# A change to a kernel

A Trainium2 kernel in raw Bass. Each change is traced through the code before it is run; then its result is given, and at the end why.

## The inputs

From the reference program:

~~~python
D_MODEL = 1024
BATCH = 1
SEQ = 1024
DEPTH = 1
GRID_W = 64
CTX_LEN = 256
MIX_DIM = D_MODEL
ATT_DIM = MIX_DIM // 2
CONV_DIM = MIX_DIM - ATT_DIM
HEAD_DIM = 64
N_HEADS = ATT_DIM // HEAD_DIM
NA_ROWS = 8
NA_COLS = 16
CONV_WIDTH = 31
D_FF = 4 * D_MODEL
IN_PROJ_DIM = 3 * ATT_DIM + 2 * CONV_DIM
N_MOD = 6
ROPE_BASE = 10000.0
EPS = 1e-6
MEM_LEN = 256
N_HEADS_MLA = 8
QK_NOPE_DIM = 64
QK_ROPE_DIM = 32
QK_HEAD_DIM = QK_NOPE_DIM + QK_ROPE_DIM
V_HEAD_DIM = 64
Q_LORA_RANK = 3 * D_MODEL // 8
KV_LORA_RANK = D_MODEL // 4
MLA_WIDTH = N_HEADS_MLA * V_HEAD_DIM
CONV_WIDTH_2 = D_MODEL // 2
CONV_K = 3
N_HEADS_MEM = 4
MEM_HEAD_DIM = 128
MEM_WIDTH = N_HEADS_MEM * MEM_HEAD_DIM
N_BRANCH = 3
Q_BLOCK = 128
IN_SIZES = (Q_LORA_RANK, KV_LORA_RANK, QK_ROPE_DIM,
            CONV_WIDTH_2, CONV_WIDTH_2, CONV_WIDTH_2,
            MEM_WIDTH,
            MLA_WIDTH, CONV_WIDTH_2, MEM_WIDTH,
            N_BRANCH * D_MODEL)
IN_WIDTH = sum(IN_SIZES)
def setup_inputs(seed=0):
    out = dict(first_inputs(seed))
    for name, value in second_inputs(seed + 1).items():
        if name != "x":
            out[name + "_2"] = value
    return out
def setup_inputs(seed=0):
    import zlib
    import numpy as np
    out = dict(_drawn_inputs(seed))
    spreads = {}
    factors = {'ctx': 2.682,
     'norm1_g': 8.0,
     'norm2_g': 5.147,
     'dw_bias': 8.0,
     'conv_ln_g': 8.0,
     'conv_ln_b': 8.0,
     'rpb': 6.693,
     'b_gate_2': 4.6,
     'q_norm_g_2': 8.0,
     'kv_norm_g_2': 7.921,
     'q_head_g_2': 8.0,
     'k_head_g_2': 8.0,
     'mem_norm_g_2': 8.0,
     'mem_q_g_2': 8.0,
     'mem_k_g_2': 8.0,
     'conv_b_2': 6.959}
    for name, (base, spread) in spreads.items():
        noise = np.random.default_rng([zlib.crc32(name.encode()), seed]).standard_normal(out[name].shape)
        drawn = base * np.exp(spread * noise) if base else spread * noise
        out[name] = __import__('jax').numpy.asarray(drawn.astype(out[name].dtype))
    for name, factor in factors.items():
        out[name] = (out[name] * factor).astype(out[name].dtype)
    return out
~~~

## The kernel

This version passes the check below. Parts that the changes do not touch are left out, as marked.

~~~python
import collections
import itertools
from contextlib import ExitStack
import numpy as np
import concourse.bass as bass
from concourse import mybir
F32 = mybir.dt.float32
F32R = mybir.dt.float32r
I32 = mybir.dt.int32
ALU = mybir.AluOpType
ACT = mybir.ActivationFunctionType
AX = mybir.AxisListType.X
P = 128
T = 1024
# ... lines 15 to 18 left out
CTX = 256
# ... lines 20 to 22 left out
HEADS = 8
HD = 64
NA_R, NA_C = 8, 16
# ... lines 26 to 28 left out
K_ROWS, K_COLS = 12, 32
# ... lines 30 to 34 left out
NOPE = 64
# ... lines 36 to 71 left out
SHARED = {tag: (kind, stages[:i]) for kind, stages in KINDS.items() for i, (tag, _) in enumerate(stages)}
# ... lines 73 to 76 left out
def build(nc, x_t, ctx_t, mem_t, w_ada, w_ada_late, units, small, rope_c, rope_s, na_bias, positions, out, x_spill,
          rs_spill, v_spill):
    def sbuf_map():
        at = (nc.sbuf_base + 63) // 64 * 64
        return at, at + 43 * 1024 + 512
    base, arena = sbuf_map()
    def fixed(name, shape, offset, dt=F32):
        return nc.alloc_sbuf_tensor_at(name, [P, *shape], dt, offset=base + offset)
    def place(name, shape, kib, dt=F32):
        return nc.alloc_sbuf_tensor_at(name, [P, *shape], dt, offset=arena + int(kib * 1024))
    KIB = 1024
# ... lines 88 to 90 left out
    tmp = fixed("tmp", [4, T], 24 * KIB)
    ident = fixed("ident", [P], 40 * KIB)
    ones = fixed("ones", [P], 40 * KIB + 512)
# ... lines 94 to 96 left out
    def sp_(name, n=1, k=0):
        return par[:, SMALL[name] + k:SMALL[name] + k + n]
# ... lines 99 to 102 left out
    eps_col = der[:, 107:108]
# ... lines 104 to 156 left out
    k_h = place("k_h", [HEADS, T], 64)
# ... lines 158 to 164 left out
    k_turned = place("k_turned", [T], 92)
# ... lines 166 to 201 left out
    aux = nc.alloc_psum_tensor("aux", [P, T], F32)
# ... lines 203 to 205 left out
    def sem(name):
        tag, _, what = name.partition("_")
        if tag in SHARED:
            name = f"{SHARED[tag][0]}_{what}"
        if name not in sems:
            sems[name] = nc.alloc_semaphore(name)
        return sems[name]
    def reach(e, name, value):
        tag, _, what = name.partition("_")
        if tag in SHARED:
            kind, before = SHARED[tag]
            value = value + sum(COUNTS.get(f"{t}_{what}", n) for t, n in before)
        e.wait_ge(sem(name), value)
# ... lines 219 to 228 left out
        def add(self, name, n=1):
# ... lines 230 to 237 left out
        pe.matmul(dst, wh, xh, start=first, stop=False)
        pe.matmul(dst, wh, xl, start=False, stop=False)
        return pe.matmul(dst, wl, xh, start=False, stop=last)
# ... lines 241 to 292 left out
    def project_tokens(pe, use, xh, xl, nk, tiles, cols, rhs):
        r = use % 2
        wait_region(pe, use)
        for i, t in enumerate(tiles):
# ... lines 297 to 303 left out
    QTR = T // 4
    assert QTR == CTX
    def packed_sums(pe, dst, src, rows=P):
        for q in range(4):
            last = pe.matmul(dst[32 * q:32 * q + 32], ones[0:rows, 0:32], src[:, q * QTR:(q + 1) * QTR], start=True, stop=True)
        return last
    def spread(pe, dst, packed):
        for q in range(4):
            pick = ident[:, 32 * q:32 * q + 1].broadcast_to([P, P])
            last = pe.matmul(dst[:, q * QTR:(q + 1) * QTR], pick, packed, start=True, stop=True)
        return last
    def column_sums(pe, tag, src, nk, width, rows=P, ready=None):
        for k in range(nk):
            reach(pe, f"{tag}_sq", k + 1)
            for lo in range(0, width, HALF):
                n = min(HALF, width - lo)
                last = pe.matmul(aux[0:rows, lo:lo + n], ones[0:rows, 0:rows], src(k)[:, lo:lo + n],
# ... lines 321 to 334 left out
    def rms_act(e, ch, tag, src, nk, width, n, scale_from_ready=None, tmp=tmp, rs=3, root=True):
# ... lines 336 to 342 left out
        if root:
            root_act(e, tag, tmp[:, rs, 0:width], aux[:, 0:width], n, eps_col)
    def root_act(e, tag, dst, src, n, eps):
        e.activation(dst, src, ACT.Sqrt, scale=1.0 / n, bias=eps).then_inc(sem(f"{tag}_root"), 1)
    def inverse_dve(e, tag, k, root):
        reach(e, f"{tag}_root", k)
        e.reciprocal(root, root).then_inc(sem(f"{tag}_rs"), 1)
        reach(e, f"{tag}_rs", k)
    def rms_pe(e, tag, nk, width, tmp=tmp):
        column_sums(e, tag, lambda k: tmp[:, k % 2], nk, width)
    def rms_dve(e, ch, tag, width, tmp=tmp, rs=3):
        inverse_dve(e, tag, 1, tmp[:, rs, 0:width])
    def norm_act(e, ch, tag, nk, width, hi, scale, bias, func=ACT.Identity, tmp=tmp):
# ... lines 356 to 361 left out
    def norm_dve(e, ch, tag, nk, width, src, hi, lo, tmp=tmp, rs=None):
# ... lines 363 to 366 left out
        for k in range(nk):
            if k >= 2:
                reach(e, f"{tag}_lo", k - 1)
            e.tensor_tensor(tmp[:, k % 2, 0:width], src(k), (tmp[:, 3] if rs is None else rs)[:, 0:width], ALU.mult)\
# ... lines 371 to 404 left out
    def ada_mod_dve(e, ch, g):
# ... lines 406 to 408 left out
        bias = sp_("b_ada", 16).rearrange("p (s k) -> p s k", s=2)[:, :, 2 * g:2 * g + 2].unsqueeze(3).broadcast_to([P, 2, 2, 2])
        e.tensor_tensor(made, turned, bias, ALU.add).then_inc(sem("ada_mod"), 1)
        reach(e, "ada_mod", g + 1)
        gain = sp_("norm1", 2, 2 * g).unsqueeze(2).broadcast_to([P, 2, 2])
        ch(e.scalar_tensor_tensor(out=der[:, 64:80].rearrange("p (two k) -> p k two", two=2)[:, 2 * g:2 * g + 2],
                                  in0=two_streams(8 + 2 * g, 2), scalar=1.0, in1=gain, op0=ALU.add, op1=ALU.mult))
    def first_sums_pe(e):
        for k in range(KD):
            reach(e, "r1_sq", k + 1)
            for q in range(4):
                last = e.matmul(aux[32 * q:32 * q + 32, 0:QTR], ones[:, 0:32], tmp[:, k % 2, q * QTR:(q + 1) * QTR],
# ... lines 420 to 427 left out
    def first_norm_dve(e, ch):
# ... lines 429 to 431 left out
        inverse_dve(e, "r1", 1, tmp[:, 3, 0:QTR])
# ... lines 433 to 435 left out
        for k in range(KD):
            if k >= 2:
                reach(e, "n1_lo", k - 1)
            e.tensor_tensor(tmp[:, k % 2], x_sb[:, k], aux[:], ALU.mult).then_inc(sem("n1_nm"), 1)
# ... lines 440 to 445 left out
    def first_pair_pe(e, pos):
# ... lines 447 to 463 left out
        spread(e, aux[:], tmp[:, 3, 0:QTR]).then_inc(sem("r1_spread"), 1)
# ... lines 465 to 475 left out
    def first_act(e):
        root_act(e, "r1", tmp[:, 3, 0:QTR], aux[:, 0:QTR], D, eps_col)
# ... lines 478 to 486 left out
    def constants_dve(e, ch):
        ch(e.memset(eps_col, EPS))
# ... lines 489 to 492 left out
        ch(e.tensor_scalar(qh_s, sp_("qh"), QK ** -0.5, None, ALU.mult))
        ch(e.tensor_tensor(both_g, sp_("final", 8), sp_("norm_2", 8), ALU.mult))
        ch(e.tensor_scalar(mq_s, sp_("mq"), P ** -0.5, None, ALU.mult))
# ... lines 496 to 513 left out
    def late_end_dve(e, ch):
        reach(e, "late_tr", 1)
        turned = late_turned.rearrange("p (n two) -> p n two", two=2)
        ch(e.tensor_tensor(mod_x[:, 16:16 + N_LATE], turned[:, :, 0], sp_("b_ada", N_LATE, 16), ALU.add))
        ch(e.scalar_tensor_tensor(out=a2, in0=mod_x[:, 32:40], scalar=1.0, in1=sp_("norm2", 8), op0=ALU.add, op1=ALU.mult))
    SWAP = [(i + 16) % 32 for i in range(32)]
    def proj1_pe(e, pos):
# ... lines 521 to 531 left out
        def turn_v(j):
# ... lines 533 to 536 left out
            for t in range(TT):
                e.transpose(aux[:, t * P:(t + 1) * P], tmp[:, 2 + j % 2, t * P:(t + 1) * P], ident[:])
# ... lines 539 to 563 left out
    def proj1_act(e, pos, ch):
        def v_out_act(j):
            reach(e, "v_tr", j + 1)
            if j >= 2:
                reach(e, f"v_spill{j % 2}", 16)
            copy(e, v_out[:, j % 2], aux[:].rearrange("p (t c) -> p t c", c=P)).then_inc(sem("v_turned"), 1)
            reach(e, "v_turned", j + 1)
            e.dma_start(v_spill[j].rearrange("(t p) c -> p t c", p=P), v_out[:, j % 2]).then_inc(sem(f"v_spill{j % 2}"), 16)
# ... lines 572 to 666 left out
    class Attention:
        def __init__(self, tag, heads, nkeys, bufs, score, v_of, store, bias=None, extra=None, beside_pe=None, beside_dve=None,
# ... lines 669 to 671 left out
            self.tag, self.n, self.nkeys, self.nkt = tag, heads * TT, nkeys, nkeys // P
# ... lines 673 to 677 left out
        def pe(self, e, pos):
# ... lines 679 to 683 left out
            def turn(i):
# ... lines 685 to 689 left out
                for b in range(self.nkt):
                    last = e.transpose(aux[:, b * P:(b + 1) * P], self.prob[:, i % 2, b * P:(b + 1) * P], ident[:])
# ... lines 692 to 711 left out
        def act(self, e, pos, ch):
# ... lines 713 to 725 left out
            def move(i):
# ... lines 727 to 729 left out
                copy(e, self.prob_t[:, i % 2, 0:self.split], aux[:, 0:self.split * P].rearrange("p (b k) -> p b k", k=P))\
# ... lines 731 to 738 left out
        def dve(self, e, pos, ch):
# ... lines 740 to 757 left out
            def move(i):
                if self.nkt > self.split:
# ... lines 760 to 762 left out
                    e.tensor_copy(self.prob_t[:, i % 2, self.split:self.nkt],
                                  aux[:, self.split * P:self.nkt * P].rearrange("p (b k) -> p b k", k=P))\
# ... lines 765 to 785 left out
    NA_N = HEADS // 2 * TT
    def na_pe(e, pos):
        assert pos.use % 2 == 0
        def scores(i):
# ... lines 790 to 796 left out
            rows = [slice(0, 64), slice(64, 128)]
# ... lines 798 to 802 left out
            for s in range(2):
                e.matmul(region[:, s, 0:CTX], q_t[rows[s], j, q], k_ctx[rows[s], j], start=True, stop=True)
            for lo, n in ((0, 8), (8, 4)):
                for s in range(2):
                    at = CTX + lo * K_COLS
                    last = e.matmul(region[:, s, at:at + n * K_COLS].rearrange("p (r c) -> p r c", c=K_COLS),
                                    q_rot[j][rows[s], q], keys[rows[s], lo:lo + n], start=True, stop=True)
                    if lo:
                        last.then_inc(sem("na_scored"), 1)
        def turn(i):
            p = na_prob[:, i % 3]
            for s in range(2):
# ... lines 815 to 817 left out
                for b in range(4):
                    last = e.transpose(aux[:, s * HALF + b * P:s * HALF + (b + 1) * P], p[:, s, b * P:(b + 1) * P], ident[:])
# ... lines 820 to 858 left out
    def na_act(e, pos, ch):
# ... lines 860 to 864 left out
        def move(i, s):
# ... lines 866 to 868 left out
            copy(e, na_prob_t[:, i % 2, s, 0:4], aux[:, s * HALF:(s + 1) * HALF].rearrange("p (b k) -> p b k", k=P))\
# ... lines 870 to 954 left out
    def v_pair_load(e, j, cs):
        first = FIRST_COL[cs]
        for r in range(4):
            src = v_spill[j].rearrange("(g r c) f -> r c g f", r=4, c=W_GRID)[r, first:first + K_COLS]
# ... lines 959 to 968 left out
    def conv_tap(e, ch, n):
        j, k = divmod(n, TAPS)
        src, w = glu[:, j, k:k + T], sp_("dww", 1, j * TAPS + k)
        if k == 0:
            ch(e.tensor_scalar(conv[:, j], src, w, sp_("dwb", 1, j), ALU.mult, ALU.add))
# ... lines 974 to 984 left out
    def ln_mean_pe(e):
        reach(e, "conv_sum", 3)
        for lo in (0, HALF):
            last = e.matmul(region[:, 0, lo:lo + HALF], ones[:], conv_sum[:, lo:lo + HALF], start=True, stop=True)
        last.then_inc(sem("ln_sum"), 1)
    def ln_variance_pe(e):
        for j in range(4):
            reach(e, "ln_sq", j + 1)
            for q in range(4):
                last = e.matmul(aux[32 * q:32 * q + 32, 0:QTR], ones[:, 0:32], tmp_b[:, j, q * QTR:(q + 1) * QTR],
# ... lines 995 to 1007 left out
    def ln_dve(e, pos, ch):
        inverse_dve(e, "lnv", 1, ln_scale[:])
        reach(e, "ln_spread", 1)
        norm_dve(e, ch, "lnn", 4, T, lambda k: conv[:, k], mixc_hi, mixc_lo, tmp_b, pv_flat)
    def ln_act(e, pos, ch):
# ... lines 1013 to 1017 left out
        e.dma_start(pos_i[RR], positions.partition_broadcast(P - NOPE)).then_inc(sem("pos_ld"), 16)
        reach(e, "ln_sqmm", 1)
        root_act(e, "lnv", ln_scale[:], aux[:, 0:QTR], 512, eps_col)
        norm_act(e, ch, "lnn", 4, T, mixc_hi, lambda k: sp_("ln_g", 1, k), lambda k: sp_("ln_b", 1, k), ACT.Silu, tmp_b)
    class Joined:
        def __init__(self, a, b):
            self.parts = a, b
        def __getitem__(self, at):
            rows, k, cols = at
            return self.parts[k // 4][rows, k % 4, cols]
# ... lines 1028 to 1060 left out
    def r2_sums_pe(e, h):
        reach(e, "r2_acc", 6)
        reach(e, "r2_sq", 8 + h)
        for q in range(4):
            t = slice(h * HALF + q * P, h * HALF + (q + 1) * P)
            rows = slice(32 * q, 32 * q + 32)
            e.matmul(aux[rows, h * HALF:h * HALF + P], ones[:, 0:32], tmp[:, 2, t], start=True, stop=False)
            last = e.matmul(aux[rows, h * HALF:h * HALF + P], ones[:, 0:32], tmp[:, 1, t], start=False, stop=True)
# ... lines 1069 to 1075 left out
    def out1_dve(e, pos, ch):
# ... lines 1077 to 1107 left out
        def inverse(h):
            inverse_dve(e, "r2", h + 1, tmp[:, 3, h * P:(h + 1) * P])
# ... lines 1110 to 1131 left out
    table_spill = [v_spill[n, 0:HALF].rearrange("(p a) c -> p (a c)", p=P - NOPE) for n in (1, 2)]
    def sine_act(e, which):
        dst = (sine_at, angle[0])[which]
        reach(e, "angle", which + 1)
        e.activation(dst[RR], angle[2][RR], ACT.Sin).then_inc(sem("table"), 1)
        reach(e, "table", which + 1)
        e.dma_start(table_spill[which], dst[RR]).then_inc(sem("pos_ld"), 16)
    def out1_act(e, pos, ch):
# ... lines 1140 to 1156 left out
        def root(h):
            reach(e, "r2_sqmm", h + 1)
            root_act(e, "r2", tmp[:, 3, h * P:(h + 1) * P], aux[:, h * HALF:h * HALF + P], D, eps_col)
# ... lines 1160 to 1177 left out
    def angle_dve(e, ch, step):
        base, turns, rest = (x[RR] for x in angle)
        c1 = 6.28125
        c2 = float(np.float32(np.round((TWO_PI - c1) * 2 ** 21) / 2 ** 21))
# ... lines 1182 to 1185 left out
        if step == 0:
            reach(e, "pos_ld", 16)
            ch(e.tensor_copy(base, pos_i[RR]))
        elif step == 1:
            ch(e.tensor_scalar(base, base, par[RR, SMALL["invf"]:SMALL["invf"] + 1], None, ALU.mult))
        elif n == 0:
            ch(e.tensor_scalar(turns, base, 1.0 / TWO_PI, quarter, ALU.mult, ALU.add))
        elif n == 1:
            ch(e.tensor_scalar(turns, turns, magic, magic, ALU.add, ALU.subtract))
        elif n == 2:
# ... lines 1196 to 1198 left out
        elif n == 3:
            ch(e.scalar_tensor_tensor(out=rest, in0=turns, scalar=-c2, in1=rest, op0=ALU.mult, op1=ALU.add))
        elif n == 4:
            ch(e.scalar_tensor_tensor(out=rest, in0=turns, scalar=-c3, in1=rest, op0=ALU.mult, op1=ALU.add))
        elif n == 5:
            ch(e.tensor_scalar(rest, rest, shift, 3.1415925, ALU.add, ALU.min))
        elif n == 6:
# ... lines 1206 to 1210 left out
    def mlp_pe(e, pos):
# ... lines 1212 to 1239 left out
        for g in range(1, MLP_GROUPS):
            for i in range(2):
                def set_free():
# ... lines 1243 to 1245 left out
                    elif i:
# ... lines 1247 to 1250 left out
    def tiles_pe(e, g):
        c, added, made = tile_chunk(g), 8 * (g - 2), FF_TILES + 8 * g
        near, far = slice(0, HALF), slice(HALF, T)
        def products(d, t, ks):
            at, s, cols = chunk_of(c + d)
            wh, wl = w_hi[at, s, cols], w_lo[at, s, cols]
# ... lines 1257 to 1285 left out
    def mlp_act(e, pos, ch, high):
# ... lines 1287 to 1349 left out
        for d in range(KD):
# ... lines 1351 to 1358 left out
            e.activation(nf_sum[:, 1 if d else 3], x1[:, d], ACT.Square, scale=sp_("final", 1, d)).then_inc(sem("nf_sq"), 1)
# ... lines 1360 to 1436 left out
    nf_a, nf_b = tmp[:, 3, 0:QTR], tmp[:, 3, QTR:2 * QTR]
    def nf_sums_pe(e):
        reach(e, "nf_acc", 14)
        packed_sums(e, aux[:, 0:QTR], nf_sum[:, 2]).then_inc(sem("nf_sqmm"), 1)
        packed_sums(e, aux[:, HALF:HALF + QTR], nf_sum[:, 3]).then_inc(sem("nf_sqmm"), 1)
# ... lines 1442 to 1477 left out
    def nf_dve(e, pos, ch):
        reach(e, "nf_sqmm", 2)
        e.tensor_scalar(nf_a, aux[:, 0:QTR], 1.0 / D, EPS, ALU.mult, ALU.add).then_inc(sem("nf_a"), 1)
        reach(e, "nf_a", 1)
        e.scalar_tensor_tensor(out=nf_b, in0=nf_a, scalar=EPS * D, in1=aux[:, HALF:HALF + QTR],
                               op0=ALU.mult, op1=ALU.add).then_inc(sem("nf_b"), 1)
        inverse_dve(e, "nf", 1, nf_b)
# ... lines 1485 to 1491 left out
    RR = slice(NOPE, P)
    LATS = NQL + NKVL
    lat_sums = {"rq": (range(NQL), aux[:, 0:QTR]), "rk": (range(NQL, LATS), aux[:, HALF:HALF + QTR])}
    lat_scale = place("lat_scale", [2, QTR], 94)
    def lat_pe(e, pos):
        def sums(tag):
            blocks, dst = lat_sums[tag]
            reach(e, "lat_sq", blocks[-1] + 1)
            for q in range(4):
                for i in blocks:
                    last = e.matmul(dst[32 * q:32 * q + 32], ones[:, 0:32], lat_sq[:, i, q * QTR:(q + 1) * QTR],
# ... lines 1503 to 1508 left out
        for i, (n, k) in enumerate(LAGGED):
# ... lines 1510 to 1524 left out
            elif n == 1:
# ... lines 1526 to 1538 left out
    def lat_act(e, pos, ch):
        def root(n, tag, blocks):
            reach(e, f"{tag}_mm", 1)
            root_act(e, tag, lat_scale[:, n], lat_sums[tag][1], P * blocks, eps_col)
# ... lines 1543 to 1555 left out
        norm_act(e, ch, "nq", NQL, T, ql_hi, lambda k: sp_("qn", 1, k), None)
# ... lines 1557 to 1559 left out
        copy(e, k_pe[RR], region[RR, use % 2]).then_inc(free[use % 2], 1)
        norm_act(e, ch, "nk", NKVL, T, kvl_hi, lambda k: sp_("kvn", 1, k), None)
    def lat_dve(e, pos, ch):
        r = RR
# ... lines 1564 to 1568 left out
        ch(e.memset(q_table[0:NOPE], 1.0))
        ch(e.tensor_copy(q_table[NOPE:QK], cos2[NOPE:QK]))
# ... lines 1571 to 1574 left out
        inverse_dve(e, "rq", 1, lat_scale[:, 0])
        reach(e, "rq_spread", 1)
        norm_dve(e, ch, "nq", NQL, T, lambda k: q_lat[:, k], ql_hi, ql_lo, rs=pv_flat)
        inverse_dve(e, "rk", 1, lat_scale[:, 1])
        reach(e, "rk_spread", 1)
        norm_dve(e, ch, "nk", NKVL, T, lambda k: kv_lat[:, k], kvl_hi, kvl_lo, rs=pv_flat)
    def k_turn_dve(e, ch, h):
        r, step = RR, h - 1
        if step == 0:
            ch(e.tensor_scalar(k_turned[r], k_pe[r], sp_("khr")[r], None, ALU.mult))
        elif step == 1:
            ch(e.stream_shuffle(tmp[r, 1], k_turned[r], SWAP))
        elif step == 2:
            ch(e.tensor_tensor(tmp[r, 1], tmp[r, 1], sin2[r], ALU.mult))
# ... lines 1589 to 1595 stand in the diff
            self.unit, self.off, self.last_of_unit, self.x, self.nk, self.m = unit, off, last_of_unit, x, nk, m
            self.rows, self.made, self.dst, self.finish, self.ready, self.before = rows, made, dst, finish, ready, before
            self.width = width
            self.packed = width == T
# ... lines 1600 to 1615 stand in the diff
                reach(e, f"{tag}_sq", h + 1)
                if h >= 2:
                    reach(e, f"{tag}_root", h - 1)
                rows, bank, width = self.heads[h].rows, (h % 2) * HALF, self.heads[h].width
                src = tmp[0:rows, 2 + h % 2]
                if self.wide:
                    for a in range(2):
                        for q in range(4):
                            at = (2 * q + a) * P
                            last = e.matmul(aux[32 * q:32 * q + 32, bank:bank + P], half_ones[0:rows, a], src[:, at:at + P],
                                            start=(a == 0), stop=(a == 1))
                elif self.heads[h].packed:
                    last = packed_sums(e, aux[:, bank:bank + QTR], src, rows)
                else:
                    last = e.matmul(aux[:, bank:bank + width], ones[0:rows], src[:, 0:width], start=True, stop=True)
                last.then_inc(sem(f"{tag}_ss"), 1)
            def spread_scale(h):
                if self.heads[h].packed:
# ... lines 1634 to 1636 left out
                    spread(e, pv_flat, self.scale_at[:, h % 2]).then_inc(sem(f"{tag}_spread"), 1)
            for h, head in enumerate(self.heads):
# ... lines 1639 to 1644 left out
                if h >= 2 and not self.wide:
                    spread_scale(h - 2)
            n = len(self.heads)
            sums(n - 1)
            if not self.wide:
                spread_scale(n - 2)
            if meanwhile:
                meanwhile()
            if not self.wide:
                spread_scale(n - 1)
        def act(self, e, pos, ch):
            tag = self.tag
# ... lines 1657 to 1672 stand in the diff
                    e.wait_ge(unit_done, head.unit + 1)
                else:
                    parts += 1
                    reach(e, f"{tag}_part", parts)
                if h >= 2:
                    reach(e, f"{tag}_ss", h - 1)
                if head.before:
                    head.before(e, h)
                copy(e, head.dst[0:head.made], region[0:head.made, use % 2, 0:head.width]).then_inc(free[use % 2], 1)
                if h:
                    root(h - 1)
                e.wait_ge(free[use % 2], use // 2 + 1)
                s = min(head.made, head.rows)
                e.activation(tmp[0:s, 2 + h % 2, 0:head.width], head.dst[0:s], ACT.Square).then_inc(sem(f"{tag}_sq"), 1)
            root(len(self.heads) - 1)
        def dve(self, e, pos, ch, beside=None):
            tag = self.tag
            def finish(h):
                packed = self.heads[h].packed
                if self.wide:
                    self.reach_wide(e, h)
                elif packed:
                    reach(e, f"{tag}_spread", sum(x.packed for x in self.heads[:h + 1]))
                rs = self.wide[h % 3] if self.wide else pv_flat if packed else self.scale_at[:, h % 2]
                self.heads[h].finish(e, ch, self.heads[h].dst, rs)
                e.sem_inc(sem(f"{tag}_sc"), 1)
# ... lines 1699 to 1705 stand in the diff
                    beside(e, ch, h)
            for h in range(len(self.heads) - late, len(self.heads)):
                finish(h)
    def scaled(gain, rows=P):
        def finish(e, ch, dst, rs):
            ch(e.scalar_tensor_tensor(out=dst[0:rows], in0=dst[0:rows], scalar=gain[0:rows], in1=rs[0:rows],
                                      op0=ALU.mult, op1=ALU.mult))
        return finish
    def q_finish(e, ch, dst, rs):
# ... lines 1715 to 1734 stand in the diff
        for g in range(4):
            use = pos.next_use()
            last = project_tokens(e, use, kvl_hi, kvl_lo, NKVL, range(2 * g, 2 * g + 2), HALF,
                                  lambda w, k: w[:, s, k * HALF:(k + 1) * HALF])
            last.then_inc(unit_done if g == 3 else sem("uv_part"), 1)
    def uv_act(e, pos, ch):
        for g in range(4):
            use = pos.next_use()
            reach(e, "hd_sc", 2 * HEADS - 1 if g == 3 else HEADS + 4)
            if g < 3:
# ... lines 1745 to 1749 left out
            if g == 1:
                reach(e, "hd_sc", HEADS + 1)
                e.wait_ge(unit_done, UNIT0["uv"])
                copy(e, q_hi[:, 0], q_h[:, 0]).then_inc(sem("qk_hi"), 1)
                copy(e, k_hi[:, 0], k_h[:, 0]).then_inc(sem("qk_hi"), 1)
    assert UNIT0["uv"] % 2 == 1
    q_hi = fixed("q_hi", [2, T], 8 * KIB, F32R)
    k_hi = fixed("k_hi", [2, T], 16 * KIB, F32R)
    q_lo = place("q_lo", [HEADS, T], 0, F32R)
    k_lo = place("k_lo", [HEADS, T], 64, F32R)
    MLA_N = HEADS * TT // 2
    probs = [prob, prob_odd]
    def mla_pe(e, pos):
# ... lines 1763 to 1775 left out
        def turn(i, s):
            reach(e, "mla_prob", 2 * i + s + 1)
            for half in range(2):
                if s or i:
                    reach(e, "mla_pt", 4 * i + 2 * s + half - 1)
                for b in range(4 * half, 4 * half + 4):
                    last = e.transpose(aux[:, b * P:(b + 1) * P], probs[i % 2][:, s, b * P:(b + 1) * P], ident[:])
# ... lines 1783 to 1802 left out
    def mla_act(e, pos, ch):
# ... lines 1804 to 1814 left out
        def move(i, s, half):
# ... lines 1816 to 1818 left out
            copy(e, prob_t[:, s, 4 * half:4 * half + 4], aux[:, half * HALF:half * HALF + HALF].rearrange("p (b k) -> p b k", k=P))\
                .then_inc(sem("mla_pt"), 1)
        for i in range(MLA_N + 1):
# ... lines 1822 to 1826 left out
            if i < MLA_N:
                exps(i, 1)
                h = i // 4 + 1
                if i % 4 == 0 and h < HEADS:
                    hi(h, q_h, q_hi)
                if i % 4 == 1 and h < HEADS:
                    hi(h, k_h, k_hi)
        pos.use += 2 * MLA_N
    def mla_dve(e, pos, ch):
        def low(h, n):
            full, high, below = ((q_h, q_hi, q_lo), (k_h, k_hi, k_lo))[n]
# ... lines 1838 to 1852 left out
        def store(i):
            h = i // 4
            rows = slice(64 * (h % 2), 64 * (h % 2) + 64)
            reach(e, "mla_summed", 2 * i + 2)
            for s in range(2):
                t = 2 * (i % 4) + s
                last = e.tensor_copy(o_heads[rows, h // 2, t * P:(t + 1) * P], pv[64 * s:64 * s + 64, i % 2, 0:P])
# ... lines 1860 to 1865 left out
        for i in range(MLA_N + 2):
# ... lines 1867 to 1874 left out
            if i < MLA_N:
                maxes(i, 1)
                h = i // 4 + 1
                if i % 4 == 1 and h < HEADS:
                    low(h, 0)
                if i % 4 == 2 and h < HEADS:
# ... lines 1881 to 1883 left out
    turned = [aux[:], pv_flat]
# ... lines 1885 to 1903 left out
    def gate_dve(e, pos, ch, tag, src=None):
# ... lines 1905 to 1926 left out
    def branch_act(e, pos, ch, b, behind=None):
        u0 = UNIT0[f"br{b}"]
        for p in range(4):
            for dd in range(2):
# ... lines 1931 to 1934 left out
                e.activation(tmp[:, dd], region[:, use % 2], ACT.Sigmoid, bias=sp_("b_gate", 1, 8 * b + 2 * p + dd))\
# ... lines 1936 to 1939 left out
    def branch_dve(e, pos, ch, b, first=False, behind=None, ahead=None):
# ... lines 1941 to 1963 left out
    far_f32 = fixed("far_f32", [4, HALF], 32 * KIB)
# ... lines 1965 to 1978 left out
    def far_lows_dve(e, tag, sums_at, k):
        far_hi, far_lo = sums_at
        for n, (which, slot) in enumerate(FAR_ORDER):
# ... lines 1982 to 1988 left out
    def far_act(e, tag, sums_at, k):
        for n, (which, slot) in enumerate(FAR_ORDER):
            reach(e, f"{tag}_made", 3 * k + n + 1)
            copy(e, sums_at[0][which][:, k], far_f32[:, slot]).then_inc(sem(f"{tag}_hi"), 1)
    def last_sum_dve(e, ch, tag, sums_at, ks=range(4)):
# ... lines 1994 to 2013 left out
    def beside_branch_dve(e, ch, p):
# ... lines 2015 to 2017 left out
        elif p == 2:
            last_sum_dve(e, ch, "far", br_far)
    def beside_branch_act(e, p):
# ... lines 2021 to 2023 left out
        elif p == 3:
# ... lines 2025 to 2032 left out
    class Pair:
        def __init__(self, chunk, number, blocks, diff, loads, banks, before, x_sums, tag, work):
            self.c, self.n, self.blocks, self.diff, self.loads = chunk, number, blocks, diff, loads
            self.banks, self.before, self.tag, self.work = banks, before, tag, work
# ... lines 2037 to 2050 left out
    def add_pair_chunks(pair, free_of, ends=(None, None)):
# ... lines 2052 to 2054 left out
        for j, (src, load, step) in enumerate([(a11, l11, None), (a11, None, s + 3), (a21, None, s + 2), (pair.diff, None, s + 1),
# ... lines 2056 to 2070 left out
    set_x = (aux[:, 0:HALF], aux[:, HALF:], region[:, 1, 0:HALF])
# ... lines 2072 to 2074 left out
    def tile_bank(g, d):
        if d % 2 == 0:
            return pv_flat
        return aux[:] if g % 2 else region[:, 0]
# ... lines 2079 to 2118 left out
    wide_banks = [(aux[:, 0:HALF], aux[:, HALF:], pv[:, 0]), (region[:, 0, 0:HALF], region[:, 0, HALF:], region[:, 1, 0:HALF])]
# ... lines 2120 to 2137 left out
    def pair_pe(e, pair, banks_free=None):
        for j in range(7):
            e.wait_ge(chunk_ready, pair.done(j))
            if j == 0 and pair.before is not None:
                e.wait_ge(second_sum, pairs[pair.before].summed(5))
                e.wait_ge(near_end, pair.before + 1)
# ... lines 2144 to 2157 left out
            at, s, cols = chunk_of(pair.c + j)
            wh, wl = w_hi[at, s, cols], w_lo[at, s, cols]
# ... lines 2160 to 2167 left out
    def part_pe(e, pos, c):
# ... lines 2169 to 2171 left out
        at, s, cols = chunk_of(c)
        wh, wl = w_hi[at, s, cols], w_lo[at, s, cols]
# ... lines 2174 to 2181 left out
    def highs_act(e):
        def high(upto):
            while high.next < min(upto, N_CHUNKS):
                c, at = chunks[high.next], chunk_of(high.next)
# ... lines 2186 to 2191 left out
                copy(e, w_hi[at], c.src).then_inc(sem("chunk_hi"), 1)
# ... lines 2193 to 2237 left out
    def mlp_blocks_sp(e):
        for s, u, half, freed in block_loads:
            if freed is not None:
                e.wait_ge(chunk_ready, freed + 1)
            elif s == 5:
# ... lines 2243 to 2246 left out
    def chunks_pool(e):
        for pair in cv_pairs:
            pair_pool(e, pair)
        for p, pair in enumerate(br_pairs):
# ... lines 2251 to 2300 left out
    def cv_dve(e, pos, ch):
# ... lines 2302 to 2304 left out
        for j in range(4):
            w = lambda k: sp_("cw", 1, 3 * j + k)
# ... lines 2307 to 2320 left out
            ch(e.tensor_scalar(res, z_pad[:, 0:T], w(0), sp_("cb", 1, j), ALU.mult, ALU.add))
# ... lines 2322 to 2347 left out
    def last_branch_act(e, pos, high):
        for p in range(4):
            pair = br_pairs[p]
            bias = [sp_("b_gate", 1, 8 + 2 * p + dd) for dd in range(2)]
# ... lines 2352 to 2386 left out
    mem_scale = head_scale
    tmp_m = place("tmp_m", [4, CTX], 80)
    mem_heads = Heads("mh", [
        Head(UNIT0["mkq"] + h, 0, True, (h2_hi, h2_lo), KD, P, P, P, q_mem[:, h], scaled(mq_s)) for h in range(MH)
    ] + [
        Head(UNIT0["mkq"] + MH + h, 0, True, (hm_hi, hm_lo), KD, P, P, P, m_k[:, h], scaled(sp_("mk")),
# ... lines 2393 to 2402 left out
    def mem_sums_pe(e):
        reach(e, "mem_sum", 2 * KD - 1)
        e.matmul(aux[:, 0:CTX], ones[:], mem_sum[:, 0], start=True, stop=True).then_inc(sem("mem_mm"), 1)
# ... lines 2406 to 2439 left out
    def x3_dve(e, ch, j):
        reach(e, f"x3_ld{j // 4}", 32 if j < 4 else 16)
        ch(e.scalar_tensor_tensor(out=x3[:, j], in0=x3[:, j], scalar=sp_("final", 1, j), in1=rs1_again[:],
# ... lines 2443 to 2447 left out
    def out2_act(e, pos, ch):
        e.wait_ge(chunk_done, LAST_PAIR_END)
        for h in range(2):
            e.dma_start(x3[:, 4 * h:4 * h + 4], x_spill[:, 4 * h:4 * h + 4]).then_inc(sem(f"x3_ld{h}"), 16)
            if h == 0:
                e.dma_start(rs1_again[:], rs_spill.rearrange("q t -> (q t)").partition_broadcast(P)).then_inc(sem("x3_ld0"), 16)
# ... lines 2454 to 2478 left out
    with nc.Block() as block:
        @block.sync
        def _(sp):
# ... lines 2482 to 2526 left out
            load_range(ATTN_SPLIT, UNIT0["mlp"] + 8)
            mlp_blocks_sp(sp)
            for s in range(2):
                sp.sem_inc(raw_loaded[s], 16 * SKIPPED_UNITS // 2)
                sp.wait_ge(chunk_ready, slot_free(s))
                load(UNIT0["lat"] + s, s)
            sp.wait_ge(chunk_done, mlp_pairs[-1].done(6))
            sp.dma_start(sin2[RR], table_spill[0]).then_inc(sem("pos_ld"), 16)
            sp.dma_start(cos2[RR], table_spill[1]).then_inc(sem("pos_ld"), 16)
            load_range(UNIT0["lat"] + 2, UNIT0["uk"])
# ... lines 2537 to 2542 stand in the diff
                    load(u, u % 2)
            load_range(UNIT0["uk"] + 6, UNIT0["cv"])
            for u in range(UNIT0["cv"], UNIT0["br1"] + 2):
                if u - UNIT0["cv"] in (2, 3):
                    sp.wait_ge(unit_done, UNIT0["cv"])
                else:
                    sp.wait_ge(unit_split, u - 1 if u < UNIT0["cv"] + 2 else u - 3)
                sp.wait_ge(raw_loaded[u % 2], 16 * (u // 2))
                sp.dma_start(raw(u), units[u]).then_inc(raw_loaded[u % 2], 16)
# ... lines 2552 to 2561 left out
        def _(pool):
# ... lines 2563 to 2575 left out
            pool.memset(ones[:], 1.0).then_inc(sem("consts"), 1)
# ... lines 2577 to 2594 left out
            reach(pool, "mla_scored", HEADS * TT)
# ... lines 2596 to 2603 left out
        def _(act):
# ... lines 2605 to 2612 left out
            act.activation(silu_wide[:].rearrange("p k (n two) -> p k n two", two=2),
                           sp_("c", 16).rearrange("p (k two) -> p k two", two=2).unsqueeze(2).broadcast_to([P, KD, 16, 2]),
# ... lines 2615 to 2621 left out
            rms_act(act, ch, "rc", lambda k: ctx_sb[:, k], KD, CTX, D, rs=2)
# ... lines 2623 to 2641 left out
            reach(act, "hd_sc", 2 * HEADS)
# ... lines 2643 to 2646 left out
            root_act(act, "rm", tmp_m[:, 3], aux[:, 0:CTX], D, eps_col)
            norm_act(act, ch, "nm", KD, CTX, hm_hi, lambda k: sp_("memn", 1, k), None, tmp=tmp_m)
# ... lines 2649 to 2667 left out
        def _(dve):
# ... lines 2669 to 2672 left out
            rms_dve(dve, ch, "rc", CTX, rs=2)
            norm_dve(dve, ch, "nc", KD, CTX, lambda k: ctx_sb[:, k], hc_hi, hc_lo, rs=tmp[:, 2])
# ... lines 2675 to 2753 left out
def _pad(a, width=1024):
    return np.concatenate([a, np.zeros((*a.shape[:-1], width - a.shape[-1]), np.float32)], axis=-1)
def _features(v):
    return np.ascontiguousarray(v.reshape(-1, P).T)
def _weight_units(a):
# ... lines 2759 to 2764 left out
    for g in range(8):
        tiles = _blocks(w2[HALF * g:HALF * (g + 1)], 4, P)
        parts += [w1[4 * g:4 * g + 4], np.concatenate([tiles[0::2], tiles[1::2]], axis=-1)]
    at = np.cumsum([0, 384, 256, 32, 512, 512, 512, 512, 512, 512, 512, 3072])
    col = lambda i: w_in2[:, at[i]:at[i + 1]]
    pe_cols = np.concatenate([np.zeros((1024, NOPE), np.float32), col(2), col(2)], axis=1)
    parts += [_blocks(col(0), 8, P), _blocks(col(1), 8, P), _blocks(pe_cols, 8, P)]
    uq = a["w_uq_2"][0].reshape(384, HEADS, QK)
    uq = np.concatenate([uq, uq[:, :, 80:96], uq[:, :, 64:80]], axis=2).reshape(384, HEADS * P)
    uq = _blocks(uq, NQL, P)
    parts += [_pad(np.concatenate(list(uq[i:i + 2]), axis=-1))[None] for i in (0, 2, 4, 6)]
    ukv = a["w_ukv_2"][0].reshape(256, HEADS, 128)
    uk = np.concatenate([ukv[:, :, 0:64], np.zeros((256, HEADS, ROPE), np.float32)], axis=2).reshape(256, HEADS * QK)
    uk = _blocks(uk, NKVL, QK)
    parts += [_pad(np.concatenate(list(uk[i:i + 3]), axis=-1))[None] for i in (0, 3, 6)]
    parts.append(_blocks(np.ascontiguousarray(ukv[:, :, 64:128]).reshape(256, 512), NKVL, 512))
    r = _blocks(col(10), 8, P)
    def branch(b, w):
        br = _blocks(w[0], 4, P)
        out = []
        for p in range(4):
            out += [r[8 * b + 2 * p], r[8 * b + 2 * p + 1], np.concatenate([br[2 * p], br[2 * p + 1]], axis=-1)]
# ... lines 2787 to 2797 left out
    parts.append(np.stack(cvs, axis=1).reshape(16, P, 1024))
    parts.append(branch(1, a["w_br_conv_2"]))
    parts.append(_blocks(a["w_out_2"][0], 8, P))
    return np.concatenate(parts)
def _late_modulation(w):
    return np.ascontiguousarray(w[:, 2048:].reshape(KD, P, 32, P).transpose(2, 1, 0, 3)).reshape(32, P, 1024)
def _small(a):
    rows = lambda v: np.concatenate([v.reshape(-1), np.zeros(P - v.size, np.float32)])[:, None]
    invf = (np.float32(10000.0) ** (-np.arange(0, ROPE, 2, dtype=np.float32) / np.float32(ROPE))).astype(np.float32)
    inv_col, sign_col = np.zeros((P, 1), np.float32), np.zeros((P, 1), np.float32)
    inv_col[NOPE:, 0] = np.concatenate([invf] * 4)
    sign_col[NOPE:, 0] = ([-1.0] * 16 + [1.0] * 16) * 2
    qh, kh = a["q_head_g_2"].reshape(-1), a["k_head_g_2"].reshape(-1)
    c2 = np.stack([a["c"].reshape(KD, P), a["c_ctx"].reshape(KD, P)], axis=-1)
    cols = {
        "c": c2.transpose(1, 0, 2).reshape(P, 16), "b_ada": _features(a["b_ada"][0]),
        "norm1": _features(a["norm1_g"][0]), "norm2": _features(a["norm2_g"][0]), "final": _features(a["final_g"]),
        "norm_2": _features(a["norm_g_2"][0]), "memn": _features(a["mem_norm_g_2"][0]),
        "ln_g": _features(a["conv_ln_g"][0]), "ln_b": _features(a["conv_ln_b"][0]), "dwb": _features(a["dw_bias"][0]),
# ... lines 2817 to 2823 stand in the diff
    }
    return np.ascontiguousarray(np.concatenate([cols[n] for n in SMALL], axis=1))
def _tokens(x):
    return np.ascontiguousarray(x.T.reshape(KD, P, -1).transpose(1, 0, 2))
def _grid_tables():
    n = HD // 4
    inv = (np.float32(10000.0) ** (-np.arange(n, dtype=np.float32) / np.float32(n))).astype(np.float32)
    t = np.arange(T)
    pos = np.stack([t // W_GRID, t % W_GRID]).astype(np.float32)
    ang = (pos[:, None, :] * inv[None, :, None]).astype(np.float32).astype(np.float64)
    c, s = np.cos(ang), np.sin(ang)
    c = np.concatenate([c, c], axis=1).reshape(64, T)
    s = np.concatenate([-s, s], axis=1).reshape(64, T)
    return np.concatenate([c, c]).astype(np.float32), np.concatenate([s, s]).astype(np.float32)
def _window_bias(rpb):
    out = np.empty((HEADS // 2, 2, 3, P, 2, K_ROWS, K_COLS), np.float32)
    for rb in range(2):
        for n, cb in enumerate([0, 1, 3]):
# ... lines 2842 to 2847 left out
            rows = np.where(inside, kr - qr + NA_R - 1, 0)
            cols = np.where(inside, kc - qc + NA_C - 1, 0)
            for h in range(HEADS):
                b = np.where(inside, rpb[h][rows, cols], np.float32(-1.0e30))
                out[h // 2, rb, n, :, h % 2] = b.reshape(P, K_ROWS, K_COLS)
    return out.reshape(-1, P, 2, WIN)
def kernel(**inputs):
# ... lines 2855 to 2872 left out
    v_spill = nc.dram_tensor("v_spill", (4, T, P), F32).ap()
    build(nc, *args, out, spill, rs_spill, v_spill)
# ... lines 2875 to 2877 left out
~~~

## The check

Each version is built for the chip and then run in the instruction-level simulator with its race detector on. The run must end, and the outputs must be finite and agree with the reference within bounds. A version can fail by a data race, a semaphore race, a deadlock, NaN or inf, wrong values, a read of memory that it has not written, or a refusal by the build. The simulator fills memory that was never written with NaN and refuses most reads of bytes that still belong to an earlier tile. The race detector takes semaphore waits and drains, with what follows from them, as order. Queue order serves between TensorE's matmuls and transposes, except in the row-tile case below; on another engine it does not order a compute instruction's write after an earlier compute instruction's read, whatever the distance. It also counts as data races, when nothing orders them, two engines on one PSUM bank and 32-partition quadrant, reads included; two matmuls from different row tiles of one tiling mode into one bank and quadrant; and two Pool instructions in which different Q7 cores both read or both write the same 16 partitions, the cores being counted from each operand's start partition. A wait on an engine's compute instruction covers its earlier compute instructions. Most reads of SBUF or PSUM bytes last written under another tensor's name are refused, padding included.

## Change 1, to the kernel above

~~~diff
--- before.py
+++ after.py
@@ -1589,7 +1589,7 @@
         elif step == 3:
             ch(e.tensor_tensor(k_turned[r], k_turned[r], cos2[r], ALU.mult))
         elif step == 4:
-            ch(e.tensor_tensor(k_turned[r], k_turned[r], tmp[r, 1], ALU.add))
+            ch(e.tensor_tensor(tmp[r, 1], k_turned[r], tmp[r, 1], ALU.add))
     class Head:
         def __init__(self, unit, off, last_of_unit, x, nk, m, rows, made, dst, finish, ready=None, before=None,
                      width=T):
@@ -1600,16 +1600,19 @@
     class Heads:
         def __init__(self, tag, heads, scale, wide=None):
             self.tag, self.heads, self.scale_at, self.wide = tag, heads, scale, wide
+        def factors(self, h):
+            return self.scale_at[:, h % 4] if self.wide else self.scale_at[:, h % 2]
         def spread_sp(self, e, h):
             reach(e, f"{self.tag}_rs", h + 1)
+            line = v_spill[0, 8 * h:8 * h + 8]
+            e.dma_start(line, self.scale_at[0:P:16, h % 4]).then_inc(sem("wide_st"), 16)
             if h >= 3:
                 reach(e, f"{self.tag}_sc", h - 2)
-            line = v_spill[0, 8 * h:8 * h + 8]
-            e.dma_start(line, self.scale_at[0:P:16, h % 2, 0:P]).then_inc(sem("wide_st"), 16)
             reach(e, "wide_st", 16 * (h + 1))
-            e.dma_start(self.wide[h % 3][:], line.rearrange("a c -> (a c)").partition_broadcast(P)).then_inc(sem(f"wide_ld{h % 2}"), 16)
+            e.dma_start(self.wide[h % 3][:], line.rearrange("a c -> (a c)").partition_broadcast(P)).then_inc(sem(f"wide_ld{h % 3}"), 16)
         def reach_wide(self, e, h):
-            reach(e, f"wide_ld{h % 2}", 16 * (h // 2 + 1))
+            moved = len([k for k in range(HEADS, h + 1) if k % 3 == h % 3])
+            reach(e, f"wide_ld{h % 3}", 16 * (h // 3 + 1 + moved))
         def pe(self, e, pos, meanwhile=None):
             tag = self.tag
             def sums(h):
@@ -1657,16 +1660,17 @@
             parts = 0
             def root(h):
                 reach(e, f"{tag}_ss", h + 1)
-                if h >= 2:
-                    if self.wide:
-                        self.reach_wide(e, h - 2)
-                    elif self.heads[h - 2].packed:
+                if self.wide:
+                    if h >= 4:
+                        reach(e, "wide_st", 16 * (h - 3))
+                elif h >= 2:
+                    if self.heads[h - 2].packed:
                         reach(e, f"{tag}_spread", sum(x.packed for x in self.heads[:h - 1]))
                     else:
                         reach(e, f"{tag}_sc", h - 1)
                 bank = (h % 2) * HALF
                 n = P if self.wide else QTR
-                root_act(e, tag, self.scale_at[:, h % 2, 0:n], aux[:, bank:bank + n], self.heads[h].rows, eps_col)
+                root_act(e, tag, self.factors(h), aux[:, bank:bank + n], self.heads[h].rows, eps_col)
             for h, head in enumerate(self.heads):
                 use = pos.next_use()
                 if head.last_of_unit:
@@ -1699,7 +1703,7 @@
             late = 2 if self.wide else 1
             for h in range(len(self.heads)):
                 pos.next_use()
-                inverse_dve(e, tag, h + 1, self.scale_at[:, h % 2, 0:P if self.wide else QTR])
+                inverse_dve(e, tag, h + 1, self.factors(h))
                 if h >= late:
                     finish(h - late)
                 if beside:
@@ -1715,20 +1719,22 @@
         scaled(qh_s)(e, ch, dst, rs)
         ch(e.tensor_tensor(dst, dst, q_table[:], ALU.mult))
     def k_finish(e, ch, dst, rs):
-        scaled(sp_("kh"), NOPE)(e, ch, dst, rs)
-        ch(e.tensor_tensor(dst[RR], k_turned[RR], rs[RR], ALU.mult))
+        scaled(sp_("kh"))(e, ch, dst, rs)
+    def k_last(e, h):
+        reach(e, "hd_sc", HEADS)
     def k_before(e, h):
         e.activation(tmp[NOPE:QK, 2 + h % 2], k_pe[NOPE:QK], ACT.Square).then_inc(sem("kpe_sq"), 1)
     half_ones = place("half_ones", [2, 32], 178.5)
     head_scale = fixed("head_scale", [2, QTR], 24 * KIB)
+    head_factors = fixed("head_factors", [4, P], 24 * KIB)
     qk_heads = Heads("hd", [
         Head(UNIT0["uq"] + h // 2, (h % 2) * NQL * P, h % 2 == 1, (ql_hi, ql_lo), NQL, P, QK, P, q_h[:, h], q_finish,
              ready=(lambda e, k: reach(e, "nq_lo", k + 1)) if h == 0 else None) for h in range(HEADS)
     ] + [
         Head(UNIT0["uk"] + h // 3, (h % 3) * NKVL * QK, h % 3 == 2 or h == HEADS - 1, (kvl_hi, kvl_lo), NKVL, QK, QK, NOPE,
              k_h[:, h], k_finish, ready=(lambda e, k: reach(e, "nk_lo", k + 1)) if h == 0 else None,
-             before=k_before if h < 2 else None) for h in range(HEADS)
-    ], head_scale, wide=[place(f"head_wide{n}", [T], at) for n, at in enumerate([168, 172, 140])])
+             before=k_before if h < 2 else k_last if h == HEADS - 2 else None) for h in range(HEADS)
+    ], head_factors, wide=[place(f"head_wide{n}", [T], at) for n, at in enumerate([168, 172, 140])])
     def uv_pe(e, pos):
         e.wait_ge(unit_split, UNIT0["uv"] + 1)
         s = UNIT0["uv"] % 2
@@ -2537,6 +2543,8 @@
             loads = iter(range(UNIT0["uk"], UNIT0["uk"] + 6))
             for h in range(2 * HEADS):
                 qk_heads.spread_sp(sp, h)
+                if h >= HEADS:
+                    sp.dma_start(k_h[RR, h - HEADS], tmp[RR, 1]).then_inc(sem(f"wide_ld{h % 3}"), 16)
                 if h in (2, 4, 6, 8, 11, 14):
                     u = next(loads)
                     sp.wait_ge(unit_split, u - 1)
@@ -2817,7 +2825,7 @@
         "dww": a["dw_kernel"][0].reshape(TAPS, 4, P).transpose(2, 1, 0).reshape(P, 4 * TAPS),
         "b_gate": _features(a["b_gate_2"][0]), "qn": _features(a["q_norm_g_2"][0]), "kvn": _features(a["kv_norm_g_2"][0]),
         "qh": rows(np.concatenate([qh, qh[80:96], qh[64:80]])),
-        "kh": rows(kh),
+        "kh": rows(np.concatenate([kh[:NOPE], np.ones(P - NOPE, np.float32)])),
         "khr": rows(np.concatenate([np.zeros(NOPE, np.float32), kh[NOPE:], kh[NOPE:]])),
         "cw": a["conv_w_2"][0].reshape(3, 4, P).transpose(2, 1, 0).reshape(P, 12), "cb": _features(a["conv_b_2"][0]),
         "mq": rows(a["mem_q_g_2"]), "mk": rows(a["mem_k_g_2"]), "invf": inv_col, "sign": sign_col,
~~~

### Trace

1. The diff, in order.
 - `k_turn_dve` step 4: the rotated sum goes to `tmp[r, 1]` instead of `k_turned[r]`.
 - `factors`, `spread_sp`, `reach_wide`: four factor slots of 128 in the wide case; the store moves ahead of the `sc` wait; loads use `wide_ld{h % 3}`; waits add `moved`.
 - `root`: the wide wait becomes `wide_st` 16*(h-3); the destination is `factors(h)`.
 - `dve`: `inverse_dve` takes `factors(h)`.
 - `k_finish`: one scaling of all 128 rows. `k_last`: new ACT wait at the seventh k head. `head_factors` [4, P] at 24 KiB.
 - SP loop: for h >= 8, a DMA `k_h[RR, h - HEADS] <- tmp[RR, 1]` on `wide_ld{h % 3}`.
 - `_small`: `kh` becomes 64 gains and 64 ones.

2. Step 4's operands. Both inputs start at partition 64, as does the output. The output is exactly `in1`, element for element, so no shifted overlap arises. `k_turned` is no longer read by `k_finish`. The new reader of the sum is the SP DMA. `step = h - 1` puts the final step at DVE trip 5 if `beside` passes h; the call `beside(e, ch, h)` agrees.

3. Is the sum finished before the first move? SP at h = 8 has passed `reach(e, f"{self.tag}_rs", h + 1)`, value 9. That increment belongs to DVE trip 8's reciprocal, after trip 5; a wait on an engine's compute instruction covers its earlier compute instructions. The read is ordered.

4. Bytes. `tmp` starts at 24 KiB with 4 KiB rows: row 0 is 24 to 28, row 1 is 28 to 32, rows 2 and 3 hold the squares. `head_factors` takes 4*128*4 = 2048 bytes, 24 to 26 KiB, inside row 0. It misses row 1, so the moved sum survives. `head_scale` occupied that same span. Each factor slot is written by ACT's root under `head_factors` before the reciprocal and the store read it. `mem_scale = head_scale` is written by its own non-wide roots over all QTR columns before use; `factors` still returns `[:, h % 2]` there.

5. Reuse of factor slots. Root 0 writes slot 0, root 3 slot 3, root 4 slot 0 again. Root 4 waits `wide_st` 16, thus store 0. Root 8 waits 80, thus stores 0 to 4, and store 4 read slot 0. Root 15 waits 192, stores 0 to 11, and store 11 used slot 3. Stores are serial: SP waits `16 * (h + 1)` within each trip before issuing the next store. No partial increment from another store can satisfy an earlier target. Finishes read `self.wide`, not the factors.

6. Wide buffer reuse. Load 3 goes to `wide[0]` and first waits `sc` 1, finish 0. Load 15 goes to `wide[0]` and waits `sc` 13, which covers finish 12. The move of the store above this wait touches only `v_spill` rows 8h to 8h+7, separate for every h, and a factor slot.

7. The shared counters. For h = 5, residue 2: loads 2 and 5, target 16*(1+1+0) = 32. For h = 8: loads 2, 5, 8 and move 8, target 16*(2+1+1) = 64. For h = 15, residue 0: loads 0, 3, 6, 9, 12, 15 and moves 9, 12, 15; target 16*(5+1+3) = 144, nine increments of 16.
 Could a later DMA fill in for an unfinished one? Load 11 shares residue 2 and waits `sc` 9, so finish 8, which itself met 64. The same holds for every h+3. Load h and move h may complete in either order, but the target demands both. The Trainium skill's page on DMA warns of two in-flight DMAs sharing a semaphore; that hazard needs a wait on a partial total, and here the only wait is on the full total.

8. Destination of the moves. `k_h` at 64 KiB has 4 KiB slots; slot 7 is 92 to 96, the place of `k_turned` and `lat_scale`. Move 15 overwrites `k_turned[RR]` long after its last read at trip 5. `lat_scale` was consumed before the heads. `k_pe` may lie anywhere: its reads in `k_before` at heads 8 and 9 precede root 8 on ACT, and rs 9 follows root 8, so every move comes later.
 Each finish then reads rows 0 to 63 from ACT's copy and rows 64 to 127 from the DMA, both under `k_h`, with the DMA waited in step 7.

9. What the removed root wait ordered. Formerly root(h) waited load h-2, hence `sc` h-4. By the copy of head 14, root 12 had run, giving `sc` 8: all q finishes. Now root 12 gives only `wide_st` 144, and SP at that point guarantees only `sc` 6.
 Does a k copy overwrite `q_table`, still read by q finishes? Its placement is left out. A full-height table must have been protected by the old order; copy 8+c had `sc` c+2, so only slots 6 or 7 qualify, and slot 7 holds `k_turned`. Slot 6 is copied at head 14, exactly where `k_last` runs `reach(e, "hd_sc", HEADS)`, and head 15 follows on ACT. Move 14 follows `sc` 12. Other users of these slots' lower rows are not printed; the rotation tables and `k_pe` are used in `RR` rows, which the 64-row copy misses.

10. Deadlock. `k_last` waits finish 7, in DVE trip 9, which needs root 9, issued in ACT trip 10, before trip 14. Root h needs store h-4, which needs reciprocal h-4 and, through earlier SP trips, `sc` about h-7. DVE finish h-2 needs load h-2, which needs `sc` h-4 from trip h-2. Followed round, each chain comes back to an engine at an earlier trip. Unit loads keep their SP position, with their splitting code left out.

11. Values. Old lower rows: gain times rs. New ones: the same. Old `RR`: `k_turned * rs`; new: sum * 1.0 * rs, since rows 64 to 127 of `kh` are ones. The array has 64+64 = 128 entries, so `rows` pads by zero. `rs` is a broadcast to all 128 partitions.

12. Later users. `uv_act` waits `hd_sc` 9 before copying `k_h[:, 0]`; finish 8 includes move 8. Could a later stage overwrite `tmp[RR, 1]` while moves run? `uv_act` may start after `sc` 12; its copy destination is left out, so this cannot be closed for that copy. The visible copies write `q_hi` and `k_hi` at 8 to 24 KiB, below `tmp`. Any stage after `hd_sc` 16 is behind all moves.

13. Weighing. No printed line yields a fault. The riskiest new access is the DMA into `k_h[RR]`, closed by `reach(e, f"wide_ld{h % 3}", 16 * (h // 3 + 1 + moved))`; next is the looser ACT copy, closed by `k_last`. The remaining doubt is unseen placements. The forecast is a pass.

Verdict before the run: it passes the check (chance of passing: 85 in 100).

### Result

The version passed the check. It also gave the right result on a Trainium2 chip.

## Why change 1 passed

A near version read memory that it had not written, or went out of bounds:

~~~text
RuntimeError: Attempt to read data for sbuf tensor k_h_116 (id: 73) accessed memory that's potentially conflicting with
  - k_turned_124 (line 86, 
~~~

From that version to this one:

~~~diff
--- before.py
+++ after.py
@@ -1590,5 +1590,5 @@
             ch(e.tensor_tensor(k_turned[r], k_turned[r], cos2[r], ALU.mult))
         elif step == 4:
-            ch(e.tensor_tensor(k_turned[r], k_turned[r], tmp[r, 1], ALU.add))
+            ch(e.tensor_tensor(tmp[r, 1], k_turned[r], tmp[r, 1], ALU.add))
     class Head:
         def __init__(self, unit, off, last_of_unit, x, nk, m, rows, made, dst, finish, ready=None, before=None,
@@ -1612,5 +1612,5 @@
             e.dma_start(self.wide[h % 3][:], line.rearrange("a c -> (a c)").partition_broadcast(P)).then_inc(sem(f"wide_ld{h % 3}"), 16)
         def reach_wide(self, e, h):
-            moved = len([k for k in range(HEADS, min(h + 1, 2 * HEADS - 1)) if k % 3 == h % 3])
+            moved = len([k for k in range(HEADS, h + 1) if k % 3 == h % 3])
             reach(e, f"wide_ld{h % 3}", 16 * (h // 3 + 1 + moved))
         def pe(self, e, pos, meanwhile=None):
@@ -2544,6 +2544,6 @@
             for h in range(2 * HEADS):
                 qk_heads.spread_sp(sp, h)
-                if HEADS <= h < 2 * HEADS - 1:
-                    sp.dma_start(k_h[RR, h - HEADS], k_turned[RR]).then_inc(sem(f"wide_ld{h % 3}"), 16)
+                if h >= HEADS:
+                    sp.dma_start(k_h[RR, h - HEADS], tmp[RR, 1]).then_inc(sem(f"wide_ld{h % 3}"), 16)
                 if h in (2, 4, 6, 8, 11, 14):
                     u = next(loads)
~~~

The easiest place to break was the last k head. `k_h` starts at 64 KiB with 4 KiB slots, so slot 7 begins at 92 KiB, exactly where `k_turned` lies. `k_finish` now reads `dst` over all 128 rows, including `k_h[RR, 7]`.

The rule comes from the stated check and the message: most reads of bytes last written under another tensor's name are refused. `if h >= HEADS:` with `sp.dma_start(k_h[RR, h - HEADS], tmp[RR, 1])` satisfies it: move 15 writes those bytes as `k_h`, and `16 * (h // 3 + 1 + moved)` = 144 waits for it (six loads, three moves). Because the sum sits in `tmp[r, 1]`, which `head_factors` (24 to 26 KiB) and the squares in rows 2 and 3 miss, that move is a copy from other bytes.

The near version kept the sum in `k_turned`, stopped its moves at `h < 2 * HEADS - 1`, and waited for only 128 at h = 15. Its last finish would then read rows 64 to 127 of slot 7 as `k_h` while those bytes were still `k_turned`'s. The message names precisely those two tensors; the finish of head 15 is the likely reader. The older kernel was protected because `k_finish` wrote `dst[RR]` itself from `k_turned[RR]`.

The trace in hindsight. The forecast was right. Step 8 decided it: slot 7 is "the place of `k_turned`", yet the finish reads bytes written "both under `k_h`"; step 7 supplies the wait. Step 13 ranks the DMA into `k_h[RR]`, closed by that wait, as the riskiest new access without singling out the last slot.

Step 10 is false in "`sc` h-4 from trip h-2": `sc` h-4 is finish h-5, which runs in trip h-3. The edge still points backward, so its conclusion stands.

Step 9 rested on the left-out placement of `q_table`, and step 12 left the `uv_act` copy open. The pass settles for the checker that neither conflicts in this program; the correct chip result is consistent with it.

To carry over. When a compute write into an aliased buffer is replaced by a DMA move, check that every slot, the aliased last one included, is written under the reader's name, and that the reader's semaphore total counts that last move.
